# A change to a kernel

A Trainium2 kernel in Tile. Each change is traced through the code before it is run; then its result is given, and at the end why.

## The inputs

From the reference program:

~~~python
D_MODEL = 1024
BATCH = 1
SEQ = 512
DEPTH = 2
CHUNK = 64
N_MIXERS = 2
N_MAMBA = (DEPTH + 1) // 2
N_RWKV = DEPTH // 2
N_VRES = max(N_RWKV - 1, 0)
D_FF = 2816
FFN_HALF = 0.5
NORM_EPS = 1e-6
N_NORMS = 6
M_EXPAND = 2
M_D_INNER = M_EXPAND * D_MODEL
M_HEADDIM = 64
M_HEADS = M_D_INNER // M_HEADDIM
M_GROUPS = 8
M_HPG = M_HEADS // M_GROUPS
M_D_STATE = 128
M_D_CONV = 4
M_CONV_DIM = M_D_INNER + 2 * M_GROUPS * M_D_STATE
M_D_IN_PROJ = M_D_INNER + M_CONV_DIM + M_HEADS
M_DT_MIN = 0.001
M_DT_MAX = 0.1
M_NORM_EPS = 1e-5
R_HEAD = 64
R_HEADS = D_MODEL // R_HEAD
R_DECAY_LORA = 64
R_AAA_LORA = 64
R_MV_LORA = 32
R_GATE_LORA = 128
R_N_SHIFT = 6
R_LNX_EPS = 64e-5
R_L2_EPS = 1e-12
kernel_name = "hybrid_mamba2_rwkv7_macaron_sandwich"
_first_inputs = setup_inputs
_narrow_inputs = setup_inputs
~~~

The reference program's inputs, by name, type and shape:

~~~text
x: float32 [1, 512, 1024]
norms: float32 [2, 6, 1024]
ffn_w_in: float32 [2, 2, 1024, 5632]
ffn_w_out: float32 [2, 2, 2816, 1024]
m_in_proj: float32 [1, 1024, 6176]
m_conv_w: float32 [1, 4, 4096]
m_conv_b: float32 [1, 4096]
m_dt_bias: float32 [1, 32]
m_A_log: float32 [1, 32]
m_D: float32 [1, 32]
m_norm_w: float32 [1, 2048]
m_out_proj: float32 [1, 2048, 1024]
r_mix: float32 [1, 6, 1024]
r_w_rkv: float32 [1, 3, 1024, 1024]
r_w_o: float32 [1, 1024, 1024]
r_w0: float32 [1, 1024]
r_w1: float32 [1, 1024, 64]
r_w2: float32 [1, 64, 1024]
r_a0: float32 [1, 1024]
r_a1: float32 [1, 1024, 64]
r_a2: float32 [1, 64, 1024]
r_v0: float32 [0, 1024]
r_v1: float32 [0, 1024, 32]
r_v2: float32 [0, 32, 1024]
r_g1: float32 [1, 1024, 128]
r_g2: float32 [1, 128, 1024]
r_k_k: float32 [1, 1024]
r_k_a: float32 [1, 1024]
r_r_k: float32 [1, 16, 64]
r_lnx_w: float32 [1, 1024]
r_lnx_b: float32 [1, 1024]
~~~

## The kernel

This version passes the check below. Parts that the changes do not touch are left out, as marked.

~~~python
from contextlib import ExitStack
from itertools import chain
import numpy as np
import concourse.bass as bass
import concourse.bacc as bacc
import concourse.tile as tile
from concourse import mybir
from concourse.bass_utils import run_bass_kernel_spmd
F32 = mybir.dt.float32
F32R = mybir.dt.float32r
I32 = mybir.dt.int32
AF = mybir.ActivationFunctionType
ALU = mybir.AluOpType
ORDERED = {mybir.EngineType.Activation, mybir.EngineType.DVE, mybir.EngineType.Pool}
PSUM = bass.MemoryType.PSUM
DRAM = bass.MemoryType.DRAM
P = 128
T = 512
HT = 256
HALF = (slice(0, 256), slice(256, 512))
SLAB = 1024
D = 1024
KD = D // P
DFF = 2816
KF = DFF // P
EPS = 1e-6
MG = 8
MH = 32
MEPS = 1e-5
V_NORM = 0
V_CW = 96
V_CB = V_CW + 128
V_D = V_CB + 32
V_NW = V_D + 16
V_DT = V_NW + 16
V_AL = V_DT + 1
V_MIX = V_AL + 32
V_W0 = V_MIX + 48
V_A0 = V_W0 + 8
V_KK = V_A0 + 8
V_KA = V_KK + 8
V_RK = V_KA + 8
V_LW = V_RK + 8
V_LB = V_LW + 8
V_END = V_LB + 8
C_ID, C_ONE, C_TRI = 0, 128, 256
C_END = 384
R_SCAN, R_AB, R_G, R_BO, R_CM, R_SEL = 0, 512, 640, 1024, 1152, 1280
R_END = 1536
NP = 8
DECAY = float(np.exp(-0.5))
REPS = 64e-5
def step(g, n=1):
    for _ in range(n):
        next(g, None)
class Stream:
    def __init__(self, nc, raw, split, aps, ahead=6, split_ahead=4):
        self.nc, self.raw, self.split, self.aps = nc, raw, split, aps
        self.loaded, self.parts = [], []
        self.pos = 0
        self.lo_eng = nc.vector
        self.ahead, self.split_ahead = ahead, split_ahead
        self.limit = len(aps)
        self.hold = False
    def _load(self, upto):
        while len(self.loaded) < min(upto + 1, self.limit):
            ap = self.aps[len(self.loaded)]
            n = ap.shape[-1]
            t = self.raw.tile([P, SLAB], F32, tag="raw", name=f"raw{len(self.loaded)}")
            self.nc.sync.dma_start(t[:, :n], ap)
            self.loaded.append((t, n))
    def _split(self, upto):
        while len(self.parts) < min(upto + 1, self.limit):
            i = len(self.parts)
            self._load(i)
            t, n = self.loaded[i]
            hi = self.split.tile([P, SLAB], F32R, tag="whi", name=f"whi{i}")
            lo = self.split.tile([P, SLAB], F32R, tag="wlo", name=f"wlo{i}")
            self.nc.scalar.copy(hi[:, :n], t[:, :n])
            self.lo_eng.tensor_tensor(out=lo[:, :n], in0=t[:, :n], in1=hi[:, :n].bitcast(F32), op=ALU.subtract)
            self.parts.append((hi, lo))
    def pause_after(self, n):
        self.limit = self.pos + n
    def resume(self):
        self.limit = len(self.aps)
        self._load(self.pos + 3)
    def prefetch(self, i=None):
        i = self.pos - 1 if i is None else i
        self._load(i if self.hold else i + self.ahead)
        self._split(i if self.hold else i + self.split_ahead)
    def load_ahead(self, n):
        self._load(self.pos - 1 + n)
    def get(self):
        i = self.pos
        self.pos += 1
        self.prefetch(i)
        return self.parts[i]
class Stage:
    TAIL = 4
    URGENT = False
    def __init__(self, t, gi, scale):
        self.t, self.nc, self.gi, self.scale = t, t.nc, gi, scale
    def slabs(self):
        raise NotImplementedError
    def pre_x(self, hf, k):
        t, sl = self.t, HALF[hf]
        if hf == 0:
            if k == 0:
                self.x, self.sqs = [], []
                self.rs = t.slot("rs")
            self.x.append((t.slot("xh", F32R), t.slot("xl", F32R)))
        g = t.vec[:, self.gi * 8 + k: self.gi * 8 + k + 1]
        xh, xl = self.x[k]
        self.nc.scalar.mul(xh[:, sl], t.h[k][:, sl], g)
        t.stt(xl[:, sl], t.h[k][:, sl], g, xh[:, sl].bitcast(F32), ALU.mult, ALU.subtract)
    def ready(self, hf):
        self.sqs.append(self.t.squares(hf, 4))
    def rms_rows(self, hf):
        t = self.t
        t.row_sums(self.sqs[hf], 2)
        r = t.row_rstd(2, 1.0 / D, EPS)
        yield
        self.nc.scalar.copy(self.rs[:, HALF[hf]], t.row_spread(r, 2))
        yield
    def head(self, hf):
        raise NotImplementedError
    def start(self):
        for hf in range(2):
            for k in range(KD):
                self.pre_x(hf, k)
            self.ready(hf)
            for _ in self.head(hf):
                pass
    def update(self, hf, k, z):
        h = self.t.h[k][:, HALF[hf]]
        self.t.tt(h, h, z, ALU.add, self.nc.gpsimd if k % 2 else self.nc.vector)
        self.pre_x(hf, k)
    def body(self, nxt):
        raise NotImplementedError
class Trunk:
    def __init__(self, ctx, tc, ins, out, plan=("ffn0", "mamba", "ffn1", "ffn2", "rwkv", "ffn3")):
        nc = self.nc = tc.nc
        self.tc, self.ins = tc, ins
        self.const = ctx.enter_context(tc.tile_pool(name="const", bufs=1))
        self.small = ctx.enter_context(tc.tile_pool(name="small", bufs=4))
        self.ps = ctx.enter_context(tc.tile_pool(name="ps", bufs=8, space=PSUM))
        self.dram = ctx.enter_context(tc.tile_pool(name="dram", bufs=1, space=DRAM))
        raw = ctx.enter_context(tc.tile_pool(name="raw", bufs=4))
        split = ctx.enter_context(tc.tile_pool(name="split", bufs=8))
        self.slots = ctx.enter_context(tc.tile_pool(name="slots", bufs=56))
        make = {"ffn": Ffn, "mam": Mamba, "rwk": Rwkv}
        gis = {"ffn0": 0, "mamba": 2, "ffn1": 4, "ffn2": 6, "rwkv": 8, "ffn3": 10}
        stages = [make[p[:3]](self, gis[p], 0.5 if p[0] == "f" else 1.0) for p in plan]
        self.stream = Stream(nc, raw, split, [ap for s in stages for ap in s.slabs()])
        self.h = [self.slot("h") for _ in range(KD)]
        x = ins["x"].rearrange("p (k t) -> p k t", k=KD)
        self.vec = self.const.tile([P, V_END], F32, tag="vec", name="vec")
        self.cst = self.const.tile([P, C_END], F32, tag="cst", name="cst")
        nc.scalar.dma_start(self.vec[:, :V_CW], ins["vec"][:, :V_CW])
        for hf in range(2):
            self.stream.load_ahead(hf + 1)
            for k in range(KD):
                nc.sync.dma_start(self.h[k][:, HALF[hf]], x[:, k, HALF[hf]])
        self.stream.load_ahead(4)
        nc.sync.dma_start(self.cst, ins["cst"])
        nc.sync.dma_start(self.vec[:, V_CW:], ins["vec"][:, V_CW:])
        self.ident = self.cst[:, C_ID:C_ID + P]
        self.ones = self.cst[:, C_ONE:C_ONE + P]
        self.tri = self.cst[:, C_TRI:C_TRI + P]
        self.new_rs()
        first = stages[0]
        first.start()
        for i, st in enumerate(stages):
            st.body(stages[i + 1] if i + 1 < len(stages) else Output(self, out))
    def slot(self, name, dtype=F32):
        return self.slots.tile([P, T], dtype, tag="s", name=name)
    def bank(self, name):
        return self.ps.tile([P, T], F32, tag="ps", name=name)
    def mm(self, out, lhsT, rhs, start, stop=True):
        self.nc.tensor.matmul(out, lhsT, rhs, start=start, stop=stop, skip_group_check=True)
    def mm3(self, out, w, x, start, stop):
        self.mm(out, w[0], x[0], start, False)
        self.mm(out, w[0], x[1], False, False)
        self.mm(out, w[1], x[0], False, stop)
    def parts(self, t):
        hh, hl = self.slot("hh", F32R), self.slot("hl", F32R)
        self.nc.scalar.copy(hh, t)
        self.nc.vector.tensor_tensor(out=hl, in0=t, in1=hh.bitcast(F32), op=ALU.subtract)
        return hh, hl
    def tt(self, out, a, b, op, eng=None):
        (eng or self.nc.vector).tensor_tensor(out=out, in0=a, in1=b, op=op)
    def stt(self, out, a, s, b, op0, op1):
        self.nc.vector.scalar_tensor_tensor(out=out, in0=a, scalar=s, in1=b, op0=op0, op1=op1)
    def rsqrt(self, y, x):
        nc = self.nc
        p, n = x.shape
        t = self.small.tile([P, 64], F32, tag="rs_t", name="rs_t")[:p, :n]
        g = self.small.tile([P, 64], F32, tag="rs_g", name="rs_g")[:p, :n]
        nc.vector.tensor_scalar(out=t.bitcast(I32), in0=x.bitcast(I32), scalar1=1, scalar2=None,
                                op0=ALU.logical_shift_right)
        nc.vector.tensor_scalar(out=g.bitcast(I32), in0=t.bitcast(I32), scalar1=-1.0, scalar2=float(0x5F3759DF),
                                op0=ALU.mult, op1=ALU.add)
        for it in range(3):
            self.tt(t, g, g, ALU.mult)
            self.stt(t, t, -0.5, x, ALU.mult, ALU.mult)
            self.stt(y if it == 2 else g, t, 1.5, g, ALU.add, ALU.mult)
    def new_rs(self):
        self.rs_bank = self.bank("rs_bank")
    def row_sums(self, ssq, nb, acc=None):
        acc = self.rs_bank if acc is None else acc
        for b in range(nb):
            for j, s in enumerate(ssq):
                self.mm(acc[:, b:b + 1], s[:, b * P:(b + 1) * P], self.ones[:, 0:1],
                        start=(b == 0 and j == 0), stop=(j == len(ssq) - 1))
    def row_rstd(self, nb, mean, eps, acc=None):
        acc = self.rs_bank if acc is None else acc
        ms = self.small.tile([P, 32], F32, tag="ms", name="ms")[:, :nb]
        self.nc.vector.tensor_scalar(out=ms, in0=acc[:, :nb], scalar1=mean, scalar2=eps, op0=ALU.mult, op1=ALU.add)
        r = self.small.tile([P, 32], F32, tag="rr", name="rr")[:, :nb]
        self.rsqrt(r, ms)
        return r
    def row_spread(self, r, nb, rb=None):
        rb = self.rs_bank[:, HT:] if rb is None else rb
        for b in range(nb):
            self.mm(rb[:, b * P:(b + 1) * P], r[:, b:b + 1].broadcast_to([P, P]), self.ident, start=(b == 0))
        return rb
    def squares(self, hf, step):
        res = []
        for k in range(KD):
            s2, h = self.slot("sq")[:, :HT], self.h[k][:, HALF[hf]]
            if k % 2:
                self.tt(s2, h, h, ALU.mult)
            else:
                self.nc.scalar.square(s2, h)
            if k % step:
                self.tt(res[-1], res[-1], s2, ALU.add, self.nc.vector if hf else self.nc.gpsimd)
            else:
                res.append(s2)
        return res
    def out_phase(self, get, nk, gi, scale, nxt, side=None, wide=False):
        nc = self.nc
        mps = range(2) if wide else range(4)
        acc = [[self.bank(f"acc{hf}{mp}") for mp in mps] for hf in range(1 if side and not wide else 2)]
        side = side or iter(())
        def mm(hf, m, k, w, x):
            o = acc[hf][m // 2][:, (m % 2) * HT:(m % 2 + 1) * HT]
            c = (k % 2 * 4 + m % 4 if wide else m) * P
            self.mm3(o, [a[:, c:c + P] for a in w], [a[:, HALF[hf]] for a in x], k == 0 and m % 2 == 0, k == nk - 1)
        slab = lambda k: self.stream.get() if k % 2 == 0 or not wide else ws[-1]
        ws, xs, last = [], [], []
        tail = nk if len(acc) == 1 else 0 if wide else nxt.TAIL
        for k in range(nk):
            ws.append(slab(k))
            xs.append(get(k))
            if k < nk - tail:
                for m in range(2 * len(mps)):
                    for hf in range(2):
                        mm(hf, m, k, ws[-1], xs[-1])
                step(side)
            elif len(acc) == 1:
                for m in range(KD):
                    mm(0, m, k, ws[-1], xs[-1])
                    step(side)
        for _ in side:
            pass
        def products(hf, mp):
            for m in (2 * mp, 2 * mp + 1):
                for k in range(nk - tail, nk):
                    mm(hf, m, k, ws[k], xs[k])
        def across(hf, mps, ks=range(nk)):
            for k in ks:
                if k == len(ws):
                    ws.append(slab(k))
                for mp in mps:
                    for m in (2 * mp, 2 * mp + 1):
                        mm(hf, m, k, ws[k], xs[k])
        tg, sqs = [[], []], [[], []]
        def evac(hf, mp):
            a, sq = acc[hf][mp], self.slot("sq")
            nc.scalar.square(sq, a)
            if mp in (1, 2):
                self.tt(sqs[hf][0], sqs[hf][0], sq, ALU.add, nc.gpsimd)
            else:
                sqs[hf].append(sq)
            z = self.slot("tg")
            for j in range(2):
                g = self.vec[:, gi * 8 + 2 * mp + j:gi * 8 + 2 * mp + j + 1]
                v = slice(j * HT, (j + 1) * HT)
                nc.vector.tensor_scalar(out=z[:, v], in0=a[:, v], scalar1=g, scalar2=None, op0=ALU.mult)
            tg[hf].append(z)
        def norm(hf):
            self.row_sums([s[:, v] for s in sqs[hf] for v in HALF], 2)
            r = self.row_rstd(2, 1.0 / D / scale ** 2, EPS / scale ** 2)
            yield
            rb = self.row_spread(r, 2)
            for z in tg[hf]:
                v = z.rearrange("p (j t) -> p j t", j=2)
                self.tt(v, v, rb.unsqueeze(1).broadcast_to([P, 2, HT]), ALU.mult)
            yield
            for k in range(KD):
                nxt.update(hf, k, tg[hf][k // 2][:, HALF[k % 2]])
                if k % 2:
                    yield
            if nxt.URGENT:
                nxt.ready(hf)
            yield
        with self.tc.manual_schedule(engines=ORDERED):
            if wide:
                for hf in range(2):
                    for mp in mps:
                        evac(hf, mp)
                    acc[hf] += [self.bank(f"acc{hf}{mp}") for mp in (2, 3)]
                ws[:] = []
                self.stream.pause_after(nk // 2)
                across(0, (2, 3))
                evac(0, 2)
                evac(0, 3)
                self.new_rs()
                na = norm(0)
                for i in range(4):
                    across(1, (2,), range(i * nk // 4, (i + 1) * nk // 4))
                    step(na, (1, 1, 2, 2)[i])
                evac(1, 2)
                self.stream.resume()
                across(1, (3,))
                evac(1, 3)
            else:
                if len(acc) == 1:
                    acc.append([self.bank(f"acc1{mp}") for mp in range(4)])
                for mp in range(4):
                    if tail < nk:
                        products(0, mp)
                    evac(0, mp)
                self.new_rs()
                na = norm(0)
                for mp in range(4):
                    products(1, mp)
                    step(na, (1, 1, 2, 2)[mp])
                    evac(1, mp)
            self.stream.hold = True
            ha, nb = nxt.head(0), norm(1)
            step(na)
            step(ha, 2)
            step(nb)
            step(ha, 2)
            step(nb)
            for _ in range(5):
                step(ha)
                step(nb)
            if not nxt.URGENT:
                nxt.ready(0)
                self.stream.prefetch(self.stream.pos)
                nxt.ready(1)
            for _ in nxt.head(1):
                pass
            self.stream.hold = False
            self.stream.prefetch()
    def proj(self, outs, x, t0, n, m=P, step=P, first=True, side=None):
        for k in range(KD):
            for o, w, c in outs:
                self.mm3(o, [a[:, c + k * step: c + k * step + m] for a in w], [a[:, t0:t0 + n] for a in x[k]],
                         first and k == 0, k == KD - 1)
            if side and k in (3, 7):
                next(side, None)
class Output(Stage):
    def __init__(self, t, out):
        self.t, self.nc = t, t.nc
        self.o = out.rearrange("p (k t) -> p k t", k=KD)
    def update(self, hf, k, z):
        self.t.tt(z, z, self.t.h[k][:, HALF[hf]], ALU.add, self.nc.gpsimd if k % 2 else self.nc.vector)
        (self.nc.sync if k % 2 else self.nc.scalar).dma_start(self.o[:, k, HALF[hf]], z)
    def ready(self, hf):
        pass
    def head(self, hf):
        return iter(())
    def rms_rows(self, hf):
        return iter(())
class Ffn(Stage):
    HEAD = 2
    def slabs(self):
        f = {0: 0, 4: 1, 6: 2, 10: 3}[self.gi]
        return [self.t.ins["win"][f, j] for j in range(2 * KF)] + [self.t.ins["wout"][f, j] for j in range(KF)]
    def head(self, hf):
        t = self.t
        if hf == 0:
            self.hw = [t.stream.get() for _ in range(2 * self.HEAD)]
# ... lines 387 to 400 left out
        def tile(hf, m):
            for k in range(KD):
                t.mm3(self.hb[hf][m // 2][:, HALF[m % 2]], [a[:, k * P:(k + 1) * P] for a in self.hw[m]],
                      [a[:, HALF[hf]] for a in self.x[k]], k == 0 and m % 2 == 0, k == KD - 1)
# ... lines 405 to 419 left out
    def gate(self, j, sl, n, gu):
        t = self.t
        g, u = t.slot("g")[:, :n], t.slot("u")[:, :n]
        if j not in self.hid:
            self.hid[j] = t.slot("hid")
        t.tt(g, gu[0], self.rs[:, sl], ALU.mult)
        self.nc.scalar.activation(g, g, AF.Silu)
        t.tt(u, gu[1], self.rs[:, sl], ALU.mult)
        t.tt(self.hid[j][:, sl], g, u, ALU.mult)
    def body(self, nxt):
        t = self.t
        def gates(hf):
            for j in range(self.HEAD):
                b = self.hb[hf][j]
                self.gate(j, HALF[hf], HT, [b[:, HALF[0]], b[:, HALF[1]]])
# ... lines 435 to 438 left out
        for j in range(self.HEAD, KF):
# ... lines 440 to 447 left out
            if j == KF - 1:
                early = [t.parts(self.hid[k]) for k in range(2)]
            self.gate(j, slice(0, T), T, gu)
        t.out_phase(lambda k: early[k] if k < 2 else t.parts(self.hid[k]), KF, self.gi + 1, self.scale, nxt)
class Mamba(Stage):
    def slabs(self):
        ins = self.t.ins
        return [ins["mdt"]] + [ins["min"][j] for j in range(48)] + [ins["mout"][j] for j in range(16)]
    def head(self, hf):
        t = self.t
# ... lines 458 to 472 left out
    def softplus(self, out, x, n):
        t, nc = self.t, self.nc
        sm = lambda nm: t.small.tile([P, P], F32, tag="sp_" + nm, name=nm, bufs=1)[:, :n]
        e, s, q, p = sm("e"), sm("s"), sm("q"), sm("p")
        t.stt(e, x, -1.0, x, ALU.mult, ALU.max)
        nc.scalar.activation(e, e, AF.Exp, scale=-1.0)
        nc.vector.tensor_scalar(out=s, in0=e, scalar1=2.0, scalar2=None, op0=ALU.add)
        nc.vector.reciprocal(out=s, in_=s)
        t.tt(s, s, e, ALU.mult)
        t.tt(q, s, s, ALU.mult)
        nc.vector.tensor_scalar(out=p, in0=q, scalar1=1.0 / 17, scalar2=None, op0=ALU.mult)
        for d in (15, 13, 11, 9, 7, 5, 3):
            t.stt(p, p, 1.0 / d, q, ALU.add, ALU.mult)
        t.stt(p, p, 1.0, s, ALU.add, ALU.mult)
        nc.vector.tensor_scalar(out=e, in0=x, scalar1=0.0, scalar2=None, op0=ALU.max)
        t.stt(out, p, 2.0, e, ALU.mult, ALU.add)
    def body(self, nxt):
        t, nc = self.t, self.nc
        vec, rs = t.vec, self.rs
        sm = lambda nm: t.small.tile([P, P], F32, tag="m_" + nm, name=nm, bufs=1)
        rows_d = t.dram.tile([2, MH, T], F32, tag="mrows", name="mrows")
        yn_d = t.dram.tile([2 * MG, P, T], F32, tag="myn", name="myn")
# ... lines 495 to 497 left out
        def conv(raws):
            a = [t.slot("conv") for _ in raws]
            w = lambda ti, j: vec[:, V_CW + ti * 4 + j: V_CW + ti * 4 + j + 1]
            for z, (raw, ti) in zip(a, raws):
                nc.scalar.activation(z, raw, AF.Identity, scale=w(ti, 3), bias=vec[:, V_CB + ti: V_CB + ti + 1])
            yield
            for z, (raw, ti) in zip(a, raws):
                for s in (1, 2, 3):
                    t.stt(z[:, s:], raw[:, :T - s], w(ti, 3 - s), z[:, s:], ALU.mult, ALU.add)
            yield
            for z in a:
                nc.scalar.activation(z, z, AF.Silu)
            yield a
        def scaled(bank):
            r = t.slot("raw")
            t.tt(r, bank, rs, ALU.mult)
            return r
        def start():
# ... lines 516 to 523 left out
            t.tt(dtr, self.dtb[:MH], rs[:MH], ALU.mult)
            nc.vector.tensor_scalar(out=dtr, in0=dtr, scalar1=vec[:MH, V_DT:V_DT + 1], scalar2=None, op0=ALU.add)
            raw0 = [t.slot("raw") for _ in range(2)]
            for i in range(2):
# ... lines 528 to 545 left out
            for c in range(4):
                t.mm(pr[:MH, c * P:(c + 1) * P], da[:, c * MH:(c + 1) * MH], t.tri, c == 0)
            ar, er = t.slot("ar"), t.slot("er")
            nc.vector.tensor_copy(ar[:MH], pr[:MH])
            nc.sync.dma_start(rows_d[0], ar[:MH])
            nc.scalar.activation(er[:MH], pr[:MH], AF.Exp)
            nc.sync.dma_start(rows_d[1], er[:MH])
            nc.vector.tensor_copy(acum, pa[:, :P])
            t.tt(ee, pa[:, P:2 * P], acum, ALU.subtract)
            nc.scalar.activation(ee, ee, AF.Exp)
            nc.scalar.activation(eend, pa[:, P:2 * P], AF.Exp)
            load(0)
            bcf, xc = next(bc), conv([(scaled(self.xb), 0), (scaled(x1), 1)])
            next(xc)
            next(xc)
            zs = [scaled(z0)]
            zs.append(scaled((yield)))
            xf = next(xc)
            for z in zs:
                nc.scalar.activation(z, z, AF.Silu)
            yield bcf + xf + zs
        rows, erows = {}, {}
        def load(g):
            rows[g], erows[g] = [], []
            for h in range(4 * g, 4 * g + 4):
                for i, lst in ((0, rows), (1, erows)):
                    lst[g].append(t.slot("row"))
                    nc.sync.dma_start(lst[g][-1], rows_d[i, h:h + 1, :].broadcast_to([P, T]))
        def ssd(g, Bf, Cf, x0, x1, z0, z1):
            heads = range(4 * g, 4 * g + 4)
            hs = slice(4 * g, 4 * g + 4)
            rw, er = rows.pop(g), erows.pop(g)
            v4 = lambda z: z.rearrange("p (c i) -> p c i", c=4)
            pb, pcb = t.bank("BT"), t.bank("CB")
            for c in range(4):
                nc.tensor.transpose(pb[:, c * P:(c + 1) * P], Bf[:, c * P:(c + 1) * P], t.ident)
            for c in range(4):
                cs = slice(c * P, (c + 1) * P)
                t.mm(pcb[:, cs], Bf[:, cs], Cf[:, cs], c == 0)
            bt, cb = t.slot("bt"), t.slot("cb")
            nc.scalar.copy(bt, pb)
            t.tt(v4(cb), v4(pcb), t.tri.unsqueeze(1).broadcast_to([P, 4, P]), ALU.mult)
            yield
            xd, xe = [], []
            for cp in range(2):
                px = t.bank("xT")
                for c in range(2):
                    for q, xf in enumerate((x0, x1)):
                        nc.tensor.transpose(px[:, (2 * c + q) * P:(2 * c + q + 1) * P],
                                            xf[:, (2 * cp + c) * P:(2 * cp + c + 1) * P], t.ident)
                a, b = t.slot("xd"), t.slot("xe")
                v = lambda z: z.rearrange("p (c h d) -> p c h d", c=2, h=4)
                bc = lambda z: z[:, 2 * cp:2 * cp + 2, hs].unsqueeze(3).broadcast_to([P, 2, 4, 64])
                t.tt(v(a), v(px), bc(dt3), ALU.mult)
                t.tt(v(b), v(a), bc(ee3), ALU.mult, nc.gpsimd)
                xd.append(a)
                xe.append(b)
            for hl, h in enumerate(heads):
                r = rw[hl]
                for c in range(4):
                    nc.vector.tensor_scalar(out=r[:, c * P:(c + 1) * P], in0=r[:, c * P:(c + 1) * P],
                                            scalar1=acum3[:, c, h:h + 1], scalar2=0.0, op0=ALU.subtract, op1=ALU.min)
                nc.scalar.activation(r, r, AF.Exp)
            for r, e in zip(rw, er):
                t.tt(e, e, Cf, ALU.mult, nc.gpsimd)
                t.tt(r, r, cb, ALU.mult)
            yield
            st = []
            for c in range(3):
                pst = t.bank("dS")
                t.mm(pst[:, :256], bt[:, c * P:(c + 1) * P], xe[c // 2][:, (c % 2) * 256:(c % 2 + 1) * 256], True)
                s = t.slot("S")[:, :256]
                if c == 0:
                    nc.scalar.copy(s, pst[:, :256])
                else:
                    v = lambda z: z.rearrange("p (h d) -> p h d", h=4)
                    t.tt(v(s), v(st[-1]), eend3[:, c, hs].unsqueeze(2).broadcast_to([P, 4, 64]), ALU.mult)
                    t.tt(s, s, pst[:, :256], ALU.add)
                st.append(s)
            yield
            ys, sqs = [], []
            for q, (xf, zf) in enumerate(((x0, z0), (x1, z1))):
                py = t.bank("y")
                for c in range(4):
                    for part in range(2):
                        if part and not c:
                            continue
                        for hh in range(2):
                            hl = 2 * q + hh
                            o = py[64 * hh:64 * hh + 64, c * P:(c + 1) * P]
                            if part == 0:
                                t.mm(o, xd[c // 2][:, (c % 2) * 256 + hl * 64:(c % 2) * 256 + hl * 64 + 64],
                                     rw[hl][:, c * P:(c + 1) * P], c == 0, c == 0)
                            else:
                                t.mm(o, st[c - 1][:, hl * 64:hl * 64 + 64], er[hl][:, c * P:(c + 1) * P], False)
                y = t.slot("y")
                t.stt(y, xf, vec[:, V_D + 2 * g + q: V_D + 2 * g + q + 1], py, ALU.mult, ALU.add)
                t.tt(y, y, zf, ALU.mult, nc.gpsimd)
                s2 = t.slot("sq")
                nc.scalar.square(s2, y)
                ys.append(y)
                sqs.append(s2)
            if g + 1 < MG:
                load(g + 1)
            t.tt(sqs[0], sqs[0], sqs[1], ALU.add, nc.gpsimd)
            yield
            ga = t.bank("g_acc")
            t.row_sums([sqs[0]], 4, ga)
            r = t.row_rstd(4, 1.0 / 256, MEPS, ga)
            yield
            rb = t.row_spread(r, 4, t.bank("g_rb"))
            for q in range(2):
                nw = vec[:, V_NW + 2 * g + q: V_NW + 2 * g + q + 1]
                t.stt(ys[q], ys[q], nw, rb, ALU.mult, ALU.mult)
                nc.sync.dma_start(yn_d[2 * g + q], ys[q])
            yield
        def project(side=None):
            o = t.bank("pj")
            t.proj([(o, t.stream.get(), 0)], self.x, 0, T, side=side)
            return o
        yp = []
        def ahead(k):
            y = t.slot("yn")
            nc.sync.dma_start(y, yn_d[k])
            yp.append(t.parts(y))
        order = ExitStack()
        order.enter_context(t.tc.manual_schedule(engines=ORDERED))
        t.stream.lo_eng = nc.gpsimd
        first = start()
        next(first)
        last = project(first)
        o = project(first)
        for _ in range(2):
            first.send(last)
            last, o = o, project()
        back = ssd(0, *first.send(last))
        step(back)
        feats = {1: []}
        for n in range(7, 6 * MG + 1):
            g, s = divmod(n - 1, 6)
            if n == 8:
                t.stream.lo_eng = nc.vector
            if n == 9:
                order.close()
            feats[g].append(scaled(o))
            if s == 5:
                for i in (4, 5):
                    nc.scalar.activation(feats[g][i], feats[g][i], AF.Silu)
                for _ in back:
                    pass
                back = ssd(g, *feats.pop(g))
                feats[g + 1] = []
            if g > 1 or s == 5:
                step(back)
            if n >= 6 * MG - 2:
                ahead(n - 6 * MG + 2)
            if n < 6 * MG:
                o = project()
            if g == 1 and s < 5:
                step(back)
            if s in (1, 3):
                *_, (feats[g][s - 1], feats[g][s]) = conv([(feats[g][i], 16 + 8 * i + g if i < 2 else 2 * g + i - 2)
                                                         for i in (s - 1, s)])
        def get(k):
            for i in range(len(yp), min(k + 3, 2 * MG)):
                ahead(i)
            return yp[k]
        def rest():
            for s in (1, 2, 3, 2):
                next(back)
                for _ in range(s):
                    yield
            yield from back
        t.out_phase(get, 2 * MG, self.gi + 1, self.scale, nxt, side=rest(), wide=True)
class Rwkv(Stage):
    HEAD = 4
    URGENT = True
    def slabs(self):
        ins = self.t.ins
        k, r, v = ([ins["rkrv"][8 * m + j] for j in range(8)] for m in range(3))
        (w1, a1, g1), (w2a2, g2) = ([ins[n][j] for j in range(c)] for n, c in (("rl1", 3), ("rl2", 2)))
        return k[:6] + [w1] + k[6:] + [a1, w2a2] + r + v + [g1] + [g2] + [ins["rwo"][j] for j in range(8)]
    def pre_x(self, hf, k):
        pass
    def rms_rows(self, hf):
        return iter(())
    def ready(self, hf):
        t = self.t
        t.row_sums(t.squares(hf, 2), 2)
        self.r = t.row_rstd(2, 1.0 / D, EPS)
    def mix(self, i, sl, xs, ks=range(KD)):
        t, prev = self.t, None
        a, b = max(sl.start, 1), sl.stop
        def split(k, m, x):
            self.nc.scalar.copy(x[0][:, sl], m[:, sl])
            t.tt(x[1][:, sl], m[:, sl], x[0][:, sl].bitcast(F32), ALU.subtract, self.nc.vector if k % 3 == 2 else self.nc.gpsimd)
        for k in ks:
            c, u, m = i * 8 + k, self.u[k], t.slot("xm")
            if len(xs) <= k:
                xs.append((t.slot("xmh", F32R), t.slot("xml", F32R)))
            if k % 2:
                self.nc.scalar.mul(m[:, sl], u[:, sl], self.om[:, c:c + 1])
            else:
                self.nc.vector.tensor_scalar(out=m[:, sl], in0=u[:, sl], scalar1=self.om[:, c:c + 1], scalar2=None, op0=ALU.mult)
            t.stt(m[:, a:b], u[:, a - 1:b - 1], t.vec[:, V_MIX + c:V_MIX + c + 1], m[:, a:b], ALU.mult, ALU.add)
            if prev:
                split(*prev)
            prev = k, m, xs[k]
            yield
        split(*prev)
    def head(self, hf):
        t = self.t
        sl = HALF[hf]
        if hf == 0:
            self.hw = [t.stream.get() for _ in range(self.HEAD)]
            self.om = t.small.tile([P, 48], F32, tag="om", name="om", bufs=1)
            self.nc.vector.tensor_scalar(out=self.om, in0=t.vec[:, V_MIX:V_MIX + 48], scalar1=-1.0, scalar2=1.0,
                                         op0=ALU.mult, op1=ALU.add)
            self.u = [t.slot("u") for _ in range(KD)]
            self.xk = []
            self.pk = [t.bank("pk") for _ in range(self.HEAD)]
        rb = t.row_spread(self.r, 2, t.bank("rows")[:, :HT])
        mx = self.mix(2, sl, self.xk)
        for k in range(KD):
            t.stt(self.u[k][:, sl], t.h[k][:, sl], t.vec[:, self.gi * 8 + k: self.gi * 8 + k + 1], rb, ALU.mult, ALU.mult)
            next(mx)
            if k:
                self.keys(hf, k - 1)
            yield
        next(mx, None)
        self.keys(hf, KD - 1)
    def keys(self, hf, k):
        t, sl = self.t, HALF[hf]
        for o, w in zip(self.pk, self.hw):
            t.mm3(o[:, sl], [a[:, k * P:(k + 1) * P] for a in w], [a[:, sl] for a in self.xk[k]],
                  hf == 0 and k == 0, k == KD - 1)
    def body(self, nxt):
        t, nc = self.t, self.nc
        vec = t.vec
        ps = lambda i, v: vec[:, v + i: v + i + 1]
        ls = lambda z, c: z[:, c * 64:(c + 1) * 64]
        h_d = t.dram.tile([KD, P, T], F32, tag="rh", name="rh")
        k_d = t.dram.tile([NP, P, T], F32, tag="rk", name="rk")
        gd = t.dram.tile([P, 4, NP, P], F32, tag="rgd", name="rgd")
        td = t.dram.tile([P, 2, 32, 32], F32, tag="rtd", name="rtd")
        rd = t.dram.tile([P, 32, 32], F32, tag="rrd", name="rrd")
        ard = t.dram.tile([4, 2, P, 4, 256], F32, tag="rard", name="rard")
        bkd = t.dram.tile([4, 2, P, 4, 256], F32, tag="rbkd", name="rbkd")
        rc = []
        for j in range(3):
            z = t.slot("rc")
            nc.sync.dma_start(z, t.ins["rcst"][:, j * T:(j + 1) * T])
            rc.append(z)
        for k in range(KD):
            nc.sync.dma_start(h_d[k], t.h[k])
        scan_mask = rc[0]
        m_ab, m_g = rc[1][:, 0:P], rc[1][:, P:P + 256]
        bones, cmat, sel = rc[2][:, 0:P], rc[2][:, P:2 * P], rc[2][:, 2 * P:2 * P + 2]
        sm = lambda nm, n: t.small.tile([P, n], F32, tag=nm, name=nm, bufs=1)
        hka, ka1, hwa = sm("hka", 8), sm("ka1", 8), sm("hwa", 16)
        nc.vector.tensor_scalar(out=hka, in0=vec[:, V_KA:V_KA + 8], scalar1=0.5, scalar2=None, op0=ALU.mult)
        nc.vector.tensor_scalar(out=ka1, in0=hka, scalar1=-1.0, scalar2=1.0, op0=ALU.mult, op1=ALU.add)
        nc.vector.tensor_scalar(out=hwa, in0=vec[:, V_W0:V_W0 + 16], scalar1=0.5, scalar2=None, op0=ALU.mult)
        epc = t.small.tile([P, NP, 8], F32, tag="epc", name="epc", bufs=1)
        kss = sm("kss", 64)
        t.stream.split_ahead = 3
        t.stream.pause_after(25)
        def col_sums(acc, j, sq, nb, first):
            for b in range(nb):
                c = 2 * (nb * j + b)
                t.mm(acc[:, c:c + 2], sq[:, b * P:(b + 1) * P], sel, first and b == 0)
        def head_rows(out, r, j, nb):
            for b in range(nb):
                for h in range(2):
                    c = 2 * (nb * j + b) + h
                    t.mm(out[h * 64:h * 64 + 64, b * P:(b + 1) * P], r[:, c:c + 1].broadcast_to([P, 64]),
                         t.ident, b == 0)
            return out
        def key_out(i, bank):
            k, sq = t.slot("k"), t.slot("sq")
            nc.scalar.copy(k, bank)
            nc.scalar.activation(sq, bank, AF.Square, scale=ps(i, V_KK))
            nc.sync.dma_start(k_d[i], k)
            return sq
        def project(x):
            o = t.bank("pj")
            t.proj([(o, t.stream.get(), 0)], x, 0, T)
            return o
        def low(out, x, first, last):
            w = t.stream.get()
            for k in range(KD):
                t.mm3(out, [a[:, k * P:(k + 1) * P] for a in w], x[k], first and k == 0, last and k == KD - 1)
# ... lines 838 to 856 left out
        nc.scalar.copy(hid[64:P], pw[64:P])
        wah = t.parts(hid)
        nc.vector.tensor_scalar(out=kss, in0=kacc[:, :64], scalar1=1e-24, scalar2=None, op0=ALU.max)
        kr_n = sm("krn", 64)
        t.rsqrt(kr_n, kss)
# ... lines 862 to 864 left out
        for tag in ("whi", "wlo"):
            z = t.stream.split.tile([P, SLAB], F32, tag=tag, name="abd")
            nc.gpsimd.memset(z, 0.0)
            abd.append(z)
        def lora2(rows, i):
            o = t.bank("lora2")
            t.mm3(o, [a[rows, i * P:(i + 1) * P] for a in w2a2], [a[rows, :] for a in wah], True, True)
            return o
# ... lines 873 to 877 left out
        def load_k(i):
            ks[i] = t.slot("k")
            nc.sync.dma_start(ks[i], k_d[i])
        def rates(i):
            lw, la = lora2(slice(0, 64), i), lora2(slice(64, P), i)
            st[i] = [t.slot("sg"), t.slot("al"), t.slot("ep"), head_rows(t.bank("hrow"), kr_n, i, 4)]
            sg, al = st[i][:2]
            nc.scalar.activation(sg, lw, AF.Tanh, scale=0.5, bias=hwa[:, i:i + 1])
            nc.scalar.activation(al, la, AF.Tanh, scale=0.5, bias=hwa[:, 8 + i:9 + i])
        def decay(i):
            sg, al, e, _ = st[i]
            nc.vector.tensor_scalar(out=sg, in0=sg, scalar1=1.0, scalar2=None, op0=ALU.add)
            nc.vector.tensor_tensor_scan(out=sg, data0=scan_mask, data1=sg, initial=0.0, op0=ALU.mult, op1=ALU.add)
            nc.scalar.activation(e, sg, AF.Exp, scale=-0.5 * DECAY)
            nc.scalar.activation(sg, sg, AF.Exp, scale=0.5 * DECAY)
        def operands(i):
            en, al, e, rows = st.pop(i)
            k = ks.pop(i)
            ar = t.stream.split.tile([P, SLAB], F32, tag="whi", name="ars")
            bk = t.stream.split.tile([P, SLAB], F32, tag="wlo", name="bks")
# ... lines 898 to 903 left out
            for s in range(2):
                t.stt(a4[:, :, s, 1:], k4[:, :, s, 1:], -1.0, e4[:, :, s, :63], ALU.mult, ALU.mult)
            nc.vector.tensor_scalar(out=a4[:, :, :, 0:1], in0=k4[:, :, :, 0:1], scalar1=-1.0, scalar2=None, op0=ALU.mult)
            b5 = abd[i % 2].rearrange("p (q s h t) -> p q s h t", q=4, s=2, h=2)
            for h in range(2):
# ... lines 909 to 915 left out
        def finish_ops(i, pr):
            ar, bk, e = st[i]
            t.tt(far(ar), qs(pr), qs(e), ALU.mult)
            for d, z in ((ard, ar), (bkd, bk)):
                nc.sync.dma_start(d[:, i // 4, :, i % 4, :].transpose([1, 0, 2]), z.rearrange("p (q x) -> p q x", q=4))
        def gram(i):
            bk, bd = st.pop(i)[1], abd[i % 2]
            pm = t.bank("gram")
            for c in range(8):
                c2, cq = c % 2, c // 2
                t.mm(pm[c2 * 64:c2 * 64 + 64, cq * P:(cq + 1) * P], near(bk)[:, cq, c2, :], bd[:, c * P:(c + 1) * P], cq == 0)
            return pm
        def keep(i, pm):
            gs = t.slot("gs")
            c4 = lambda z: z.rearrange("p (c t) -> p c t", c=4)
            t.tt(c4(gs), c4(pm), m_ab.unsqueeze(1).broadcast_to([P, 4, P]), ALU.mult)
            nc.sync.dma_start(gd[:, :, i, :], c4(gs))
        def invert():
            am = [t.slot("am") for _ in range(4)]
            gsrc = gd.rearrange("(c b s) q i (h t) -> c b (q i h) s t", c=2, b=2, h=2)
            for c2 in range(2):
                for bb in range(2):
                    for j in range(2):
                        dst = am[2 * bb + j][c2 * 64:c2 * 64 + 64, :].rearrange("p (s t) -> p s t", s=16)
                        nc.sync.dma_start(dst, gsrc[c2, bb][:, j * 16:(j + 1) * 16, bb * 32:bb * 32 + 32])
            yield
            tm = [t.stream.raw.tile([P, 32, 32], F32, tag="raw", name="tm") for _ in range(2)]
# ... lines 943 to 957 left out
            for b in range(2):
                nc.sync.dma_start(td[:, b], tm[b])
            rt = [t.slot("rt") for _ in range(2)]
            for j in range(2):
                nc.scalar.copy(rt[j].rearrange("p (t s) -> p t s", t=16), tm[0][:, :, j * 16:(j + 1) * 16].transpose([0, 2, 1]))
                nc.sync.dma_start(rd[:, j * 16:(j + 1) * 16, :], rt[j].rearrange("p (t s) -> p t s", t=16))
        ident = t.ident
        arb, tz, sb = [], [], []
        def buffers(gq):
            z2 = [t.stream.split.tile([P, SLAB], F32, tag=tag, name="arb") if gq else
                  t.stream.raw.tile([P, SLAB], F32, tag="raw", name="arb") for tag in ("whi", "wlo")]
            arb.append([z2[j // 2][:, (j % 2) * T:(j % 2 + 1) * T] for j in range(4)])
            tz.append([t.slot("tz") for _ in range(2)])
            sb.append(t.slot("S"))
            for z in z2 + tz[-1] + sb[-1:]:
                nc.gpsimd.memset(z, 0.0)
# ... lines 974 to 977 left out
        def load(cq, gq):
            un = units[cq, gq] = {"ar": [], "bk": []}
            for j in range(2):
                for nm, src in (("ar", ard), ("bk", bkd)):
                    z = t.slot(nm)
                    nc.sync.dma_start(z.rearrange("p (i x) -> p i x", i=2), src[cq, gq, :, 2 * j:2 * j + 2, :])
                    un[nm].append(z)
            for il in range(4):
                for h in range(2):
                    hp = slice(64 * h, 64 * h + 64)
                    nc.sync.dma_start(arb[gq][il][hp].rearrange("p (c h t) -> p c h t", c=2, h=2)[:, :, h, :],
                                      ard[cq, gq, hp, il, :].rearrange("p (c t) -> p c t", c=2))
        def inverses(cq, gq):
            tzz = tz[gq]
            r11 = units[cq, gq]["r11"] = t.slot("r11")
            for c2 in range(2):
                ha = 1 - c2
                for bb in range(2):
                    dst = tzz[c2][ha * 64 + bb * 32:ha * 64 + bb * 32 + 32].rearrange("p (j t) -> p j t", j=8)
                    nc.sync.dma_start(dst[:, :, bb * 32:bb * 32 + 32],
                                      tsrc[c2, cq, gq * 4:gq * 4 + 4, :, bb].rearrange("i h s t -> s (i h) t"))
                nc.sync.dma_start(r11[ha * 64:ha * 64 + 32, :256].rearrange("p (j t) -> p j t", j=8),
                                  rsrc[c2, cq, gq * 4:gq * 4 + 4].rearrange("i h s t -> s (i h) t"))
        def prep(cq, gq):
# ... lines 1002 to 1005 left out
            g4 = [t.stream.split.tile([P, SLAB], F32, tag="whi" if gq else "wlo", name="G") for _ in range(2)]
# ... lines 1007 to 1084 left out
            yield
        vs, pr = [], None
        inv = iter(())
        mx = chain(self.mix(3, allt, xv), self.mix(5, allt, xg))
# ... lines 1089 to 1133 left out
        nc.scalar.activation(hid, pg, AF.Sigmoid)
        gh = t.parts(hid)
        inverses(0, 1)
        second = prep(0, 1)
# ... lines 1138 to 1185 left out
        def finish(hf):
# ... lines 1187 to 1196 left out
            ms, r = (t.small.tile([P, 32], F32, tag=nm, name=nm) for nm in ("ms", "rr"))
# ... lines 1198 to 1211 left out
        def split(i, sl):
            nc.scalar.copy(xo[i][0][:, sl], ys[i][:, sl])
            t.tt(xo[i][1][:, sl], ys[i][:, sl], xo[i][0][:, sl].bitcast(F32), ALU.subtract)
# ... lines 1215 to 1235 left out
        def last():
            yield from advance(*us[-1])
            yield from finish(1)
            for k in range(KD):
                t.h[k] = t.slot("h")
                nc.sync.dma_start(t.h[k], h_d[k])
            t.stream.split_ahead = 4
        t.out_phase(lambda k: xo[k], KD, self.gi + 1, self.scale, nxt, side=last())
def layouts(inputs):
# ... lines 1245 to 1251 left out
    tiles = w[:, :6144].reshape(KD, P, 48, P).transpose(2, 1, 0, 3)
    order = []
    for g in range(MG):
        order += [32 + g, 40 + g, 16 + 2 * g, 17 + 2 * g, 2 * g, 2 * g + 1]
    a["min"] = tiles[order].reshape(48, P, KD * P)
    a["mout"] = f("m_out_proj")[0].reshape(8, 2, P, 2, T).transpose(3, 0, 2, 1, 4).reshape(16, P, D)
    col = lambda v, n: v.reshape(n, P).T
# ... lines 1259 to 1277 left out
    a["rwo"] = f("r_w_o")[0].reshape(8, P, D)
    i, j = np.arange(P)[:, None] % 64, np.arange(P)[None, :] % 64
    one = lambda m: m.astype(np.float32)
    strict, incl, same = one(i < j), one(i <= j), np.kron(np.eye(2), np.ones((64, 64))).astype(np.float32)
# ... lines 1282 to 1293 left out
def kernel(**inputs):
    nc = bacc.Bacc("TRN2", target_bir_lowering=False, num_devices=1)
    arrays = layouts(inputs)
    ins = {k: nc.dram_tensor(f"in_{k}_dram", v.shape, mybir.dt.from_np(v.dtype), kind="ExternalInput").ap()
           for k, v in arrays.items()}
    out = nc.dram_tensor("out_0_dram", (P, KD * T), F32, kind="ExternalOutput").ap()
    with tile.TileContext(nc) as tc, ExitStack() as ctx:
        Trunk(ctx, tc, ins, out)
    r = run_bass_kernel_spmd(nc, [{f"in_{k}_dram": v for k, v in arrays.items()}], core_ids=[0])
    o = r.results[0]["out_0_dram"].reshape(P, KD, T).transpose(2, 1, 0).reshape(1, T, D)
    return np.ascontiguousarray(o)
~~~

## The check

Each version is built for the chip and then run in the instruction-level simulator with its race detector on. The run must end, and the outputs must be finite and agree with the reference within bounds. A version can fail by a data race, a semaphore race, a deadlock, NaN or inf, wrong values, a read of memory that it has not written, or a refusal by the build. The simulator fills memory that was never written with NaN and refuses most reads of bytes that still belong to an earlier tile. Tile gives a tile its slot at its first write; tiles of one tag take their slots in the order in which the code first writes them, while other ready work may be reordered; a deadlock over slots is found when the kernel is built.

## Change 1, to the kernel above

~~~diff
--- before.py
+++ after.py
@@ -249,6 +249,9 @@
         slab = lambda k: self.stream.get() if k % 2 == 0 or not wide else ws[-1]
         ws, xs, last = [], [], []
         tail = nk if len(acc) == 1 else 0 if wide else nxt.TAIL
+        order = ExitStack()
+        if wide:
+            order.enter_context(self.tc.manual_schedule(engines=ORDERED))
         for k in range(nk):
             ws.append(slab(k))
             xs.append(get(k))
@@ -263,6 +266,7 @@
                     step(side)
         for _ in side:
             pass
+        order.close()
         def products(hf, mp):
             for m in (2 * mp, 2 * mp + 1):
                 for k in range(nk - tail, nk):
@@ -663,11 +667,14 @@
             o = t.bank("pj")
             t.proj([(o, t.stream.get(), 0)], self.x, 0, T, side=side)
             return o
-        yp = []
-        def ahead(k):
-            y = t.slot("yn")
-            nc.sync.dma_start(y, yn_d[k])
-            yp.append(t.parts(y))
+        yl, yp = [], []
+        def ahead(loads, parts):
+            for k in range(len(yl), min(loads, 2 * MG)):
+                yl.append(t.slot("yn"))
+                nc.sync.dma_start(yl[k], yn_d[k])
+            for k in range(len(yp), min(parts, 2 * MG)):
+                yp.append(t.parts(yl[k]))
+                yl[k] = None
         order = ExitStack()
         order.enter_context(t.tc.manual_schedule(engines=ORDERED))
         t.stream.lo_eng = nc.gpsimd
@@ -698,7 +705,7 @@
             if g > 1 or s == 5:
                 step(back)
             if n >= 6 * MG - 2:
-                ahead(n - 6 * MG + 2)
+                ahead(n - 6 * MG + 4, n - 6 * MG + 3)
             if n < 6 * MG:
                 o = project()
             if g == 1 and s < 5:
@@ -707,11 +714,10 @@
                 *_, (feats[g][s - 1], feats[g][s]) = conv([(feats[g][i], 16 + 8 * i + g if i < 2 else 2 * g + i - 2)
                                                          for i in (s - 1, s)])
         def get(k):
-            for i in range(len(yp), min(k + 3, 2 * MG)):
-                ahead(i)
+            ahead(k + 6, k + 3)
             return yp[k]
         def rest():
-            for s in (1, 2, 3, 2):
+            for s in (1, 2, 4, 2):
                 next(back)
                 for _ in range(s):
                     yield
~~~

### Trace

1. The diff, in order.
   - `out_phase`: a new local `order = ExitStack()`. If `wide`, it enters `manual_schedule(engines=ORDERED)` before the `for k in range(nk)` loop, and closes it after the side is drained.
   - `body` of Mamba: `yp` becomes `yl, yp`. `ahead(loads, parts)` separates the DMA from `yn_d[k]` into slot `yn` (tag "s", 56 slots) from the split by `t.parts`.
   - The n loop: `ahead(n - 6*MG + 4, n - 6*MG + 3)` for n = 46, 47, 48.
   - `get`: `ahead(k + 6, k + 3)`.
   - `rest`: yield counts change from (1, 2, 3, 2) to (1, 2, 4, 2).

2. Scheduling context. Could the new one open inside another? Mamba's own `order` is closed at n == 9, and `out_phase` is called after n = 48. In `out_phase`, `order.close()` runs before `with self.tc.manual_schedule(engines=ORDERED)`. The two contexts are disjoint, and `order` is a local name in both functions. For non-wide stages the stack is empty and closing it does nothing. ORDERED holds Activation, DVE and Pool; the loads go on `nc.sync` and the matmuls on `nc.tensor`. Within the loop the written order puts `get(k)` before the matmuls that use `xs[-1]`, and each side segment reads only what it or earlier code produced, so program order on those three engines is followable.

3. New `ahead`, first trips.
   - n = 46: `ahead(2, 1)` loads k = 0, 1 and splits k = 0, giving `yp` length 1.
   - n = 47: `ahead(3, 2)` loads 2 and splits 1.
   - n = 48: `ahead(4, 3)` loads 3 and splits 2.
   - `get(0)`: `ahead(6, 3)` loads 4 and 5; `yp` already has 3 entries, so no split.
   - `get(1)`: `ahead(7, 4)` loads 6 and splits 3, which was loaded at n = 48.
   
   Every split index is below the load index by construction. `yl[k] = None` drops only the Python name after `t.parts` has recorded its reads. The list keeps its length, so `len(yl)` remains the next index.

4. Slot growth. At most three loaded and unsplit `yn` tiles are added. At n = 46: h 8, x 16, rs 1, rows for group 7 8, ys and sq about 3, the features and conv of group 7 about 8, then two `yn` and two parts. That is near 48 of 56. At k = 3 of the out phase: h 8, parts 0..5 12, three `yn`, four x/z features, xd and xe 4, rw and er 8, S 3, bt and cb 2, y and sq 4. That is also about 48. At `get(13)` all 16 splits exist: 32 + 8 = 40, with no `yn` outstanding. No shortage shows in the printed lines.

5. Who writes `yn_d`, and when? Only `nc.sync.dma_start(yn_d[2 * g + q], ys[q])` in `ssd`, in its last segment. The segments of `ssd` up to each yield are:
   - 1: BT/CB
   - 2: xT, xd, xe and decay rows
   - 3: dS
   - 4: y
   - 5: row sums and rstd
   - 6: spread, normalise, and the two `yn_d` writes
   
   For g = 7 the writes are rows 14 and 15.

6. Rows 0 to 13. At n = 48, divmod(47, 6) = (7, 5). `for _ in back: pass` finishes `ssd(6)`, so rows 12 and 13 are written in program order before `back = ssd(7, ...)`. Loads before `get(7)` touch at most index 11, `get(7)` index 12, `get(8)` index 13. All of those follow their writer, and the tracked DRAM tile dependency orders the load after the write.

7. Rows 14 and 15 under the new `rest`. After creation, `if g > 1 or s == 5: step(back)` runs segment 1. The loop in `out_phase` has nk = 16, `len(acc)` = 2 because `wide`, and `tail` = 0, so `step(side)` runs once at the end of every k. Counting calls of the side:
   - call 1 (k = 0): `next(back)` runs segment 2, s = 1
   - call 2 (k = 1): segment 3; call 3 (k = 2): bare yield, s = 2
   - call 4 (k = 3): segment 4; calls 5, 6, 7 (k = 4, 5, 6): bare yields, s = 4
   - call 8 (k = 7): segment 5; call 9 (k = 8): bare yield, s = 2
   - call 10 (k = 9): `yield from back` runs segment 6, which writes rows 14 and 15
   
   With the old 3, each of the later entries sits one call sooner, so segment 6 fell at k = 8.

8. Is row 14 loaded before call 10? In each trip `xs.append(get(k))` precedes the matmuls and `step(side)`. At `get(9)`, `ahead(15, 12)` runs `range(14, 15)`: `get(8)` had brought `len(yl)` to 14. So `nc.sync.dma_start(yl[14], yn_d[14])` is written during trip k = 9 before the same trip's call 10, which writes `yn_d[14]`. `yn_d` is one fresh DRAM tile, `[2 * MG, P, T]`, with row 14 written nowhere else. Recorded program order is read, then write: dependency tracking makes the write wait for the read, never the reverse. Both DMAs are on the sync queue and the read is issued first. The load therefore takes never-written bytes.

9. Correction check on the bound: is index k + 5 or k + 6 the furthest? The loop is `range(len(yl), min(loads, 16))` with loads = k + 6, so the furthest is k + 5. For k = 9 that is 14, confirming step 8. `get(10)` loads 15 after call 10 and is right. Only row 14 is hit, by exactly one trip.

10. Consequence. `get(11)` runs `ahead(17, 14)`, splitting 13; `get(12)` splits `yl[14]` into hh and hl by `nc.scalar.copy` and a subtract, and k = 14 multiplies it into every accumulator. The unwritten fill would spread through the whole Mamba output, but its first event is the DMA read of row 14. No later copy replaces `yl[14]`.

11. PSUM. The accumulators take four banks, and the side's banks are allocated in the same order as before; the longer pause moves segments 5 and 6 by one trip, still before the side drain and the evacuations. No new bank overlap arises. `start` and `head` are partly left out, but neither can write `yn_d` row 14, whose value is produced by `ssd(7)`.

12. Weighing. The scheduling context, slot budget, split order and row 15 close. The row 14 load comes ahead of its writer in the same trip, on every schedule, because the recorded order itself is reversed. The forecast is a read of DRAM that was never written, with NaN as the later symptom if the read itself is let through.

Verdict before the run: it reads memory that it has not written, or goes out of bounds (chance of passing: 3 in 100).

### Result

The version produced NaN or inf.

~~~text
NonfiniteError: myn_3620 has 65536 nan elements, 100%
~~~

## Trying a fix

Step 8 found it: `myn_3620` is the DRAM tile `yn_d`, and 65536 elements are 128 × 512, all of row 14. Its load must follow `ssd(7)`'s store; shortening the load lead in `get` supplies that and keeps the split, the ordered loop and the longer pause.

~~~diff
--- before.py
+++ after.py
@@ -715,5 +715,5 @@
                                                          for i in (s - 1, s)])
         def get(k):
-            ahead(k + 6, k + 3)
+            ahead(k + 5, k + 3)
             return yp[k]
         def rest():
~~~

Row 14 is now loaded by `get(10)` and row 15 by `get(11)`, both after side call 10 at the end of k = 9, which stores them. Splits still trail loads, by two rows. One tile fewer is outstanding, so the slot budget only eases. The remaining risk is that the newly ordered out-phase loop hides a slot or bank deadlock, yet the failing version was built and run, so that is unlikely. Chance of passing: 93 in 100.

The patched version passed the check.

The run confirms that loading row 14 one trip later removes the read of unwritten DRAM; the patched version was not run on a chip. The patch cures the order and writes no explicit wait; with the store recorded first, Tile makes the load wait for it. It gives up one trip of load lead and keeps the rest of the change. Restoring 3 in `rest` would do as well by count (not run). The message gives no row index; row 14 is inferred from the code.

## Why change 1 failed

A load recorded before the only write of its row gets the old bytes, because Tile turns that pair into a write that waits for the read; the rule comes from the order in the code. Before the change, `get(12)` was the first to load row 14, well after segment 6 in trip 8. On a chip the load would bring in whatever DRAM held before.

The trace in hindsight. The forecast was right about the cause: steps 7 to 9 decided it by counting the calls of the side, and the recount agrees. Step 12 put NaN as the later symptom; the message reports it at the DRAM tile itself, the source of the read. The slot sums of step 4 are estimates, but their conclusion holds: a deadlock over slots is found when the kernel is built, and the failing version was built and ran as far as the NaN. The patched version passed with the new scheduling context and the longer pause in place, which supports step 2 and shows that neither needed to be undone. No second fault appeared.

To carry over. When a change moves a load earlier or delays the generator that writes its source, count calls by hand and check for each row that the write is recorded before the load, because Tile keeps the recorded order of a read and a write of the same bytes and does not turn it round.
